# A change to a kernel

A Trainium2 kernel in Tile. Each change is traced through the code before it is run; then its result is given, and at the end why.

## The inputs

From the reference program:

~~~python
D_MODEL = 1024
BATCH = 1
SEQ = 1024
DEPTH = 2
MIX_W = D_MODEL
SSD_HEAD_DIM = 64
SSD_INNER = MIX_W // 2
SSD_HEADS = SSD_INNER // SSD_HEAD_DIM
SSD_GROUPS = 2
SSD_HPG = SSD_HEADS // SSD_GROUPS
SSD_STATE = 128
SSD_CONV_K = 4
SSD_CHUNK = 256
SSD_CONV_CH = SSD_INNER + 2 * SSD_GROUPS * SSD_STATE
SSD_PROJ_W = SSD_INNER + SSD_CONV_CH + SSD_HEADS
POOL_W = MIX_W // 4
POOL_WINDOWS = (2, 4, 8, 16)
POOL_GROUPS = len(POOL_WINDOWS)
POOL_CH = POOL_W // POOL_GROUPS
ATT_HEAD_DIM = 64
ATT_W = MIX_W - SSD_INNER - POOL_W
ATT_HEADS = ATT_W // ATT_HEAD_DIM
ATT_PATTERNS = ((128, 1), (512, 4), (2048, 16))
ATT_BLOCK = 128
ROT_DIM = ATT_HEAD_DIM // 4
ROPE_THETA = 500000.0
IN_W = SSD_PROJ_W + POOL_W + 3 * ATT_W
FFN_DIM = 2816
FFN_CONV_K = 3
NORM_EPS = 1e-6
kernel_name = "hybrid_ssd_pool_dilated_attn_trunk"
F32 = jnp.float32
_drawn_inputs = setup_inputs
def setup_inputs(seed: int = 0) -> dict:
    key = jax.random.key(seed)
    ks = jax.random.split(key, 24)
    nrm = lambda k, shape, scale: jax.random.normal(k, shape, F32) * scale
    dt = jnp.exp(jax.random.uniform(ks[9], (DEPTH, SSD_HEADS), F32) * (math.log(0.1) - math.log(0.001))
                 + math.log(0.001))
    return {
        "x": nrm(ks[0], (BATCH, SEQ, D_MODEL), 1.0),
        "c": nrm(ks[1], (BATCH, D_MODEL), 1.0),
        "positions": (jax.random.randint(ks[2], (BATCH, 1), 0, 1024, jnp.int32)
                      + jnp.arange(SEQ, dtype=jnp.int32)[None, :]),
        "ada_w": nrm(ks[3], (DEPTH, D_MODEL, 6 * D_MODEL), 0.5 * D_MODEL ** -0.5),
        "ada_b": nrm(ks[4], (DEPTH, 6 * D_MODEL), 0.02),
        "norm1_g": 1.0 + nrm(ks[5], (DEPTH, D_MODEL), 0.02),
        "w_in": nrm(ks[6], (DEPTH, D_MODEL, IN_W), D_MODEL ** -0.5),
        "ssd_conv_w": nrm(ks[7], (DEPTH, SSD_CONV_K, SSD_CONV_CH), SSD_CONV_K ** -0.5),
        "ssd_conv_b": nrm(ks[8], (DEPTH, SSD_CONV_CH), 0.02),
        "ssd_dt_bias": dt + jnp.log(-jnp.expm1(-dt)),
        "ssd_a_log": jnp.log(jax.random.uniform(ks[10], (DEPTH, SSD_HEADS), F32, 1.0, 16.0)),
        "ssd_d": 1.0 + nrm(ks[11], (DEPTH, SSD_HEADS), 0.02),
        "ssd_norm_g": 1.0 + nrm(ks[12], (DEPTH, SSD_INNER), 0.02),
        "pool_w": nrm(ks[13], (DEPTH, POOL_GROUPS, POOL_CH, POOL_CH), POOL_CH ** -0.5),
        "pool_scale": 1.0 + nrm(ks[14], (DEPTH, POOL_W), 0.02),
        "w_out": nrm(ks[15], (DEPTH, MIX_W, D_MODEL), MIX_W ** -0.5),
        "norm2_g": 1.0 + nrm(ks[16], (DEPTH, D_MODEL), 0.02),
        "ffn_up": nrm(ks[17], (DEPTH, D_MODEL, 2 * FFN_DIM), D_MODEL ** -0.5),
        "ffn_conv_w": nrm(ks[18], (DEPTH, FFN_CONV_K, 2 * FFN_DIM), FFN_CONV_K ** -0.5),
        "ffn_conv_b": nrm(ks[19], (DEPTH, 2 * FFN_DIM), 0.02),
        "ffn_down": nrm(ks[20], (DEPTH, FFN_DIM, D_MODEL), FFN_DIM ** -0.5),
        "final_g": 1.0 + nrm(ks[21], (D_MODEL,), 0.02),
    }
def setup_inputs(seed=0):
    import zlib
    import numpy as np
    out = dict(_drawn_inputs(seed))
    spreads = {}
    factors = {'norm1_g': 5.718,
     'ssd_conv_b': 29.745,
     'ssd_d': 64.0,
     'ssd_norm_g': 48.961,
     'pool_scale': 8.0,
     'norm2_g': 6.903,
     'ffn_conv_b': 7.22,
     'final_g': 7.428}
    for name, (base, spread) in spreads.items():
        noise = np.random.default_rng([zlib.crc32(name.encode()), seed]).standard_normal(out[name].shape)
        drawn = base * np.exp(spread * noise) if base else spread * noise
        out[name] = __import__('jax').numpy.asarray(drawn.astype(out[name].dtype))
    for name, factor in factors.items():
        out[name] = (out[name] * factor).astype(out[name].dtype)
    return out
~~~

## The kernel

This version passes the check below. Parts that the changes do not touch are left out, as marked.

~~~python
import math
from contextlib import ExitStack
import concourse.bass as bass
import concourse.tile as tile
from concourse import mybir
from concourse._compat import with_exitstack
F32 = mybir.dt.float32
F32R = mybir.dt.float32r
BF16 = mybir.dt.bfloat16
I32 = mybir.dt.int32
AF = mybir.ActivationFunctionType
ALU = mybir.AluOpType
AX = mybir.AxisListType
PSUM = bass.MemoryType.PSUM
T = 1024
D = 1024
L = 2
EPS = 1e-6
# ... lines 19 to 24 stand in the diff
_n = 0
for _k, _w in _COLS:
    _OFF[_k] = _n
    _n += _w
NPAR = _n
CH_B = (4, 8)
CH_C = (5, 9)
CH_XS = (6, 7, 10, 11)
# ... lines 33 to 35 left out
def tile_trunk(ctx, tc, xT_d, c_d, ck_d, adas_d, pos_d, par_d, fg_d, adaw_d, win_d, wv_d, poolw_d, wout_d, up_d, down_d, down4_d,
               cmask_d, crow_d, out_d):
    nc = tc.nc
    mm = nc.tensor.matmul
    dve = nc.vector
    act = nc.scalar
    const = ctx.enter_context(tc.tile_pool(name="const", bufs=1))
    hp = ctx.enter_context(tc.tile_pool(name="hp", bufs=16))
    iop = ctx.enter_context(tc.tile_pool(name="iop", bufs=16))
    p4p = ctx.enter_context(tc.tile_pool(name="p4p", bufs=3))
    p2p = ctx.enter_context(tc.tile_pool(name="p2p", bufs=3))
    rawp = ctx.enter_context(tc.tile_pool(name="rawp", bufs=2))
    whp = ctx.enter_context(tc.tile_pool(name="whp", bufs=4))
    wlp = ctx.enter_context(tc.tile_pool(name="wlp", bufs=4))
    smp = ctx.enter_context(tc.tile_pool(name="smp", bufs=2))
    psA = ctx.enter_context(tc.tile_pool(name="psA", bufs=2, space=PSUM))
    psB = ctx.enter_context(tc.tile_pool(name="psB", bufs=4, space=PSUM))
    drp = ctx.enter_context(tc.tile_pool(name="drp", bufs=1, space=bass.MemoryType.DRAM))
    nosync = mybir.DependencyInfo(mybir.DependencyClass.NoSync, mybir.DependencyReason.DATA)
    insync = mybir.DependencyInfo(mybir.DependencyClass.Sync, mybir.DependencyReason.DATA)
    def after(ins, dep, info=nosync):
        if dep is not None:
            tc.add_manual_dep(ins.ins, dep.ins.name, info, reason="order of the phases")
        return ins
    def ht(name):
# ... lines 61 to 68 stand in the diff
        return psA.tile([128, T], F32, tag="pa", name=name)
    def pb(name, tag):
        return psB.tile([128, 512], F32, tag=tag, name=name, bufs=2 if tag == "ps" else 1)
# ... lines 72 to 84 stand in the diff
    ccol = const.tile([128, 8], F32, name="ccol")
    par = [const.tile([128, NPAR], F32, name=f"par{l}") for l in range(L)]
    mod = [const.tile([128, 48], F32, name=f"mod{l}") for l in range(L)]
    mod2 = const.tile([128, 8], F32, name="mod2")
    acol = [const.tile([128, 16], F32, name=f"acol{l}") for l in range(L)]
    nc.gpsimd.memset(ones, 1.0)
# ... lines 91 to 97 left out
    def P(l, key, i=0, n=1):
# ... lines 99 to 113 left out
    C1 = 6.28125
# ... lines 115 to 117 left out
    dve.scalar_tensor_tensor(rr, kk_, -C2, rr, ALU.mult, ALU.add)
    dve.scalar_tensor_tensor(rr, kk_, -C3, rr, ALU.mult, ALU.add)
    PI_ = 3.1415925
    dve.tensor_scalar(rr, rr, PI_, -PI_, op0=ALU.min, op1=ALU.max)
    act.activation(trig[:, 1, :], rr, AF.Sin)
    dve.tensor_scalar(trig[:, 2, :], trig[:, 1, :], -1.0, None, op0=ALU.mult)
    dve.tensor_scalar(kk_, rr, math.pi / 2, -2 * math.pi, op0=ALU.is_gt, op1=ALU.mult)
# ... lines 125 to 130 stand in the diff
        for i in range(2):
            raw = rawp.tile([128, 528], F32, tag="raw", name="araw")
            r = raw[:, 0:512]
            nc.sync.dma_start(r, adaw_d[l, j, :, HALF[i]])
            dve.scalar_tensor_tensor(r, r, 1.0, cact[:, HALF[i]], ALU.mult, ALU.mult,
                                     accum_out=mod[l][:, j:j + 1] if i == 0 else mod2[:, j % 8:j % 8 + 1])
        if j % 8 == 7:
            s = slice(j - 7, j + 1)
            dve.tensor_tensor(mod[l][:, s], mod[l][:, s], mod2, op=ALU.add)
            ada_fin(l, j // 8, 0, 8)
# ... lines 141 to 147 left out
    def wcast(raw, n):
        hi = whp.tile([128, 528], F32R, tag="wh", name="whi")
        lo = wlp.tile([128, 528], F32R, tag="wl", name="wlo")
# ... lines 151 to 157 left out
    def table(dep):
        return after(nc.scalar.preload_act_table_set("natural_log_exp_and_others"), dep)
    def rstd_from(ss_ps, n, out, tmp, tab):
        after(act.activation(out, ss_ps, AF.Ln, bias=eps, scale=1.0 / n), tab)
        act.activation(out, out, AF.Exp, scale=-0.5)
        dve.scalar_tensor_tensor(tmp, out, -0.5 / n, out, ALU.mult, ALU.mult)
        dve.scalar_tensor_tensor(tmp, ss_ps, n * EPS, tmp, ALU.add, ALU.mult)
        dve.scalar_tensor_tensor(out, tmp, 1.5, out, ALU.add, ALU.mult)
# ... lines 166 to 184 stand in the diff
        act.activation(hi[k][:, hs], t, AF.Identity, bias=shc)
        dve.scalar_tensor_tensor(lo[k][:, hs], t, shc, hi[k][:, hs].bitcast(F32), ALU.add, ALU.subtract)
# ... lines 187 to 206 stand in the diff
        else:
            w, ps = chunk_w(src), pa(name)
            proj_half(w, ps, hi, lo, 0)
        proj_half(w, ps, hi, lo, 1)
# ... lines 211 to 217 stand in the diff
        act.copy(hi, raw)
        dve.tensor_tensor(lo, raw, hi.bitcast(F32), op=ALU.subtract)
        return cols(hi, lo, 4)
    def wraw(src, n):
        raw = rawp.tile([128, 528], F32, tag="raw", name="wraw")
        nc.sync.dma_start(raw[:, 0:n], src)
        return raw[:, 0:n]
    hh = htiles("h1")
    acc = p4("xacc")
    for k in range(8):
        if k == 0:
            act.activation(acc, x[k], AF.Square)
        else:
            sq = p4("xsq")
# ... lines 232 to 234 left out
    rs = p4("xrs")
    for hf in range(2):
        ps = pb("xps", ("pt", "po")[hf])
# ... lines 238 to 240 left out
    for hn in range(2):
# ... lines 242 to 244 left out
        for kk in range(4):
# ... lines 246 to 256 left out
        for k in range(hn * 4, hn * 4 + 4):
            raw = io("araw")
            nc.sync.dma_start(raw, adaw_d[0, k])
            dve.scalar_tensor_tensor(raw, raw, 1.0, cact, ALU.mult, ALU.mult, accum_out=mod[0][:, k:k + 1])
            ada_fin(0, 0, k, 1)
            t = p4("xt")
            act.activation(t, x[k], AF.Identity, scale=acol[0][:, k:k + 1], bias=mod[0][:, k:k + 1])
            act.copy(hh[0][k], t)
# ... lines 265 to 271 stand in the diff
    x_d = drp.tile([8, 128, T], F32, name="x_d")
    def mixer_start(l, hi, lo, wv):
        vs = [io(f"V{i}")[:].rearrange("p (b n) -> p b n", n=256) for i in range(2)]
        return {"l": l, "h": (hi, lo), "w": wv, "V": vs, "dt": sm("dtt", 64)}
    def vproj(st, blocks, tags):
        tiles = []
# ... lines 278 to 283 left out
        hi, lo = st["h"]
        for k in range(8):
            wh, wl = st["w"][k // 2]
            o = (k % 2) * 264
            for ps, b in zip(tiles, blocks):
                hc = hi[k][:, b * 128:(b + 1) * 128]
                lc = lo[k][:, b * 128:(b + 1) * 128]
# ... lines 291 to 293 left out
        for ps, b in zip(tiles, blocks):
            act.copy(st["V"][b // 4][:, b % 4, :], ps[:, 0:256])
            dve.tensor_tensor(st["dt"][:, b * 8:b * 8 + 8], ps[:, 256:264], P(st["l"], "dtb", 0, 8), op=ALU.add)
    def layer(l, hi, lo, end, st):
        nonlocal x
        cwh = sm("cwh", 40)
        dve.tensor_scalar(cwh, par[l][:, _OFF["cw"]:_OFF["cw"] + 40], 0.5, None, op0=ALU.mult)
# ... lines 301 to 325 stand in the diff
        qkproj(0)
        qkproj(1)
# ... lines 328 to 333 stand in the diff
        act.activation(u1, dtt, AF.Abs)
        act.activation(u1, u1, AF.Exp, scale=-1.0)
        dve.tensor_scalar(u2, u1, 1.0, None, op0=ALU.add)
        rc = sm("rc", 64)
        dve.reciprocal(rc, u2)
        act.activation(dtsp, u2, AF.Ln)
        dve.tensor_scalar(u2, u2, -1.0, None, op0=ALU.add)
        dve.tensor_tensor(u1, u1, u2, op=ALU.subtract)
        dve.tensor_tensor(u1, u1, rc, op=ALU.mult)
        dve.tensor_tensor(dtsp, dtsp, u1, op=ALU.add)
# ... lines 344 to 365 left out
        for hf in range(2):
            tp = pb("acsTp", "pt")
            for c in range(4):
                nc.tensor.transpose(tp[0:16, c * 128:c * 128 + 128], zf[:, hf * 4 + c, :], ident)
            act.copy(acsT[32 * hf:32 * hf + 16, :], tp[0:16, :])
        dt3 = dtsp[:].rearrange("p (b h) -> p b h", h=8)
        ds3 = dts[:].rearrange("p (b h) -> p b h", h=8)
        cd3 = cdec[:].rearrange("p (b h) -> p b h", h=8)
        def stack(j):
# ... lines 375 to 381 stand in the diff
                act.copy(kk[h][a], k[a])
# ... lines 383 to 439 stand in the diff
            act.activation(acc, ps, AF.Identity, bias=cwh[:, 32 + cc:33 + cc], scale=cwh[:, 24 + cc:25 + cc])
            for s in (1, 2, 3):
                w = cwh[:, (3 - s) * 8 + cc:(3 - s) * 8 + cc + 1]
                dve.scalar_tensor_tensor(acc[:, s:T], ps[:, 0:T - s], w, acc[:, s:T], ALU.mult, ALU.add)
            for hf in range(2):
                th = p2("th", "th", 2)
                act.activation(th, acc[:, HALF[hf]], AF.Tanh)
                dve.scalar_tensor_tensor(acc[:, HALF[hf]], th, 1.0, acc[:, HALF[hf]], ALU.add, ALU.mult)
            return acc
        def zsilu(j):
            ps = proj(win_d[l, CH_Z[j]], hi, lo, f"z{j}")
            z = io(f"z{j}")
            for hf in range(2):
                hs = HALF[hf]
                th = p2("th", "th", 2)
                act.activation(th, ps[:, hs], AF.Tanh, scale=0.5)
                dve.scalar_tensor_tensor(z[:, hs], th, 1.0, ps[:, hs], ALU.add, ALU.mult)
            return z
        def ssd_chunk(g, c, Bt, Ct, xs, H):
            cs = slice(c * 128, (c + 1) * 128)
            h4 = slice(g * 4, g * 4 + 4)
            pr = pb("pr", "ps")
# ... lines 462 to 481 left out
            for h in range(4):
                act.activation(L3[:, h], bc[:, h * 128:(h + 1) * 128], AF.Relu, scale=-1.0,
                               bias=acs[:, c * 8 + g * 4 + h:c * 8 + g * 4 + h + 1])
            if c > 0:
                for hh in range(2):
                    pp = slice(64 * hh, 64 * hh + 64)
                    act.activation(E3[pp], bc4[pp, :, hh], AF.Exp)
            act.activation(Lm, Lm, AF.Exp, scale=-1.0)
            dve.tensor_tensor(L3, L3, cb[:, 0:128].unsqueeze(1).to_broadcast([128, 4, 128]), op=ALU.mult)
            Hn = None
            if c < 7:
# ... lines 493 to 499 stand in the diff
                    hv = Hn[:].rearrange("p (h e) -> p h e", h=4)
                    dve.tensor_tensor(hv, H[:].rearrange("p (h e) -> p h e", h=4),
                                      cd3[:, c, h4].unsqueeze(2).to_broadcast([128, 4, 64]), op=ALU.mult)
                    dve.tensor_tensor(Hn, Hn, st[:, 0:256], op=ALU.add)
            Yp = pb("Yp", "po")
            for h in range(4):
                p0 = 64 * (h % 2)
# ... lines 507 to 516 left out
            for j in range(2):
                dve.scalar_tensor_tensor(xs[j][:, cs], xs[j][:, cs], P(l, "dsk", g * 2 + j), yo[:, j * 128:(j + 1) * 128],
                                         ALU.mult, ALU.add)
            return Hn
        def ssd_norm(g):
            Y = xs[2 * g:2 * g + 2]
            for j in range(2):
# ... lines 524 to 530 stand in the diff
                for j in range(2):
                    dve.scalar_tensor_tensor(Y[j][:, hs], Y[j][:, hs], P(l, "sng", g * 2 + j), rs, ALU.mult, ALU.mult)
                yield
        def split(src, h_, l_, halves=(0, 1)):
            for hf in halves:
                act.copy(h_[:, HALF[hf]], src[:, HALF[hf]])
                dve.tensor_tensor(l_[:, HALF[hf]], src[:, HALF[hf]], h_[:, HALF[hf]].bitcast(F32), op=ALU.subtract)
            return h_, l_
        def pool_in(cc):
            ps = proj(win_d[l, CH_U[cc]], hi, lo, f"u{cc}")
            u = io(f"u{cc}")
            act.copy(u, ps)
            return u
        def pool(cc, u):
            s = p4("ps0")
            act.copy(s[:, 0:1], u[:, 0:1])
            dve.tensor_tensor(s[:, 1:T], u[:, 1:T], u[:, 0:T - 1], op=ALU.add)
            def dbl(src, w, p0):
                o = p4("ps1")
                act.copy(o[p0:128, 0:w], src[p0:128, 0:w])
                dve.tensor_tensor(o[p0:128, w:T], src[p0:128, w:T], src[p0:128, 0:T - w], op=ALU.add)
                return o
            if cc == 0:
                res = [(s, 0), (dbl(s, 2, 64), 64)]
            else:
                s = dbl(s, 2, 0)
                s = dbl(s, 4, 0)
                res = [(s, 0), (dbl(s, 8, 64), 64)]
            for gi, (r, p0) in enumerate(res):
                w = (2, 4, 8, 16)[cc * 2 + gi]
                pp = slice(p0, p0 + 64)
                if gi == 0:
                    pd = p4("pd")
                dve.scalar_tensor_tensor(pd[pp], r[pp], 1.0 / w, u[pp], ALU.mult, ALU.subtract)
                e = sm("early", 16)
                dve.tensor_tensor(e[pp], r[pp, 0:16], crow[pp, 16 + cc * 16:32 + cc * 16], op=ALU.mult)
                dve.tensor_tensor(pd[pp, 0:16], e[pp], u[pp, 0:16], op=ALU.subtract)
            h_, l_ = ht("plh"), ht("pll")
            pw = smp.tile([128, 128], F32, tag="pw", name="pw", bufs=1)
            nc.scalar.dma_start(pw, poolw_d[l, cc])
            for hf in range(2):
                pp_ = pb("plp", "pt")
                mm(pp_, pw, pd[:, HALF[hf]], start=True, stop=True)
                sc = P(l, "psc", cc)
                act.activation(h_[:, HALF[hf]], pp_, AF.Identity, scale=sc)
                dve.scalar_tensor_tensor(l_[:, HALF[hf]], pp_, sc, h_[:, HALF[hf]].bitcast(F32), ALU.mult, ALU.subtract)
            return h_, l_
        todo = [p * 8 + k for p in (2, 4, 3) for k in range(8)] if l == 0 else []
        oT = [None, None]
        Bt, Ct, xs, z, us = [None] * 2, [None] * 2, [None] * 4, [None] * 4, [None] * 2
        def ssd(g):
            H = None
# ... lines 583 to 681 stand in the diff
            ps = proj(up_d[l, cc], h2, l2, name, begun.pop(0) if begun else None)
            acc = p4(name)
            act.activation(acc, ps, AF.Identity, bias=P(l, "fb", cc), scale=P(l, "fw", 88 + cc))
            for s in (1, 2):
                dve.scalar_tensor_tensor(acc[:, s:T], ps[:, 0:T - s], P(l, "fw", (2 - s) * 44 + cc), acc[:, s:T],
                                         ALU.mult, ALU.add)
            return acc
        for f in range(NFF):
# ... lines 690 to 697 left out
            if l == 0:
                for _ in range(3):
                    if todo:
                        ada_col(*todo.pop(0))
            gf = f // FG - 1
            if f % FG == FG - 1 and 0 <= gf < NDN:
# ... lines 704 to 711 stand in the diff
        return pb("dn", ("ps", "ps", "po")[cnt_[0] % 3])
    def accum_pair(src, m, gcol, l):
        mh, ml = zip(*m)
        w = wload(src[0], 512) + wload(src[1], 512)
# ... lines 716 to 725 stand in the diff
    def accum_quad(src, m, gcol, l):
        mh, ml = zip(*m)
# ... lines 728 to 768 stand in the diff
                vproj(nst, range(4), ("pa", "pa"))
                for ch in range(2):
                    w = [c for i in range(2) for c in wspare(wraw(win_d[n, ch, :, HALF[i]], 512), ch + i < 2)]
                    nst[ch] = (w, pa("qk0"))
# ... lines 773 to 782 stand in the diff
    m = np.zeros((2, 128, 1024), np.float32)
# ... lines 784 to 794 stand in the diff
    r[:48, 8:16] = (np.arange(48)[:, None] % 8 == np.arange(8)[None, :])
    for c in range(2):
        for g in range(2):
            w = (2, 4, 8, 16)[2 * c + g]
            r[64 * g:64 * g + 64, 16 + 16 * c:32 + 16 * c] = 1.0 / np.minimum(np.arange(1, 17), w)
    return m, r
def layout(i):
# ... lines 802 to 831 left out
    q0, k0, v0, u0 = 1800, 2056, 2312, 1544
    st = [q0, k0, q0 + 128, k0 + 128, 1024, 1280, 512, 640, 1152, 1408, 768, 896, 0, 128, 256, 384, u0, u0 + 128]
# ... lines 834 to 838 left out
    pw = np.zeros((L, 2, 128, 128), np.float32)
# ... lines 840 to 853 left out
def kernel(**inputs):
# ... lines 855 to 858 left out
    for name, v in layout(inputs).items():
        arrays[f"in_{name}"] = v
        args.append(nc.dram_tensor(f"in_{name}", v.shape, mybir.dt.from_np(v.dtype), kind="ExternalInput").ap())
    args.append(nc.dram_tensor(_OUT, (8, 128, T), F32, kind="ExternalOutput").ap())
# ... lines 863 to 867 left out
~~~

## The check

Each version is built for the chip and then run in the instruction-level simulator with its race detector on. The run must end, and the outputs must be finite and agree with the reference within bounds. A version can fail by a data race, a semaphore race, a deadlock, NaN or inf, wrong values, a read of memory that it has not written, or a refusal by the build. The simulator fills memory that was never written with NaN and refuses most reads of bytes that still belong to an earlier tile. Tile gives a tile its slot at its first write; tiles of one tag take their slots in the order in which the code first writes them, while other ready work may be reordered; a deadlock over slots is found when the kernel is built.

## Change 1, to the kernel above

~~~diff
--- before.py
+++ after.py
@@ -19,6 +19,11 @@
 NFF = 22
 FG = 2
 NDN = 9
+ADA = 2
+ORDER = ("B0 a2 C0 a3 X0 a3 X1 a5 z0 b2 s2 B1 b4 s4 z1 b4 s3 b3 C1 X2 X3 u0 t1 m2 u1 t1 p0 z2 t2 p1 z3 t2 o x q1 t1 q1 t1 "
+         "y n1 v0 n1 v1 q6")
+WP4 = 8 * 132
+CUTS = ((0, 512, 1024), (0, 512, 1024), (0, 512, 1024))
 _COLS = [("n1g", 8), ("n2g", 8), ("adab", 48), ("cw", 32), ("cb", 8), ("sng", 4), ("psc", 2),
          ("fw", 132), ("fb", 44), ("dsk", 4), ("dtb", 8), ("alog", 8)]
 _OFF = {}
@@ -61,8 +66,8 @@
         return hp.tile([128, T], F32R, tag="h", name=name)
     def io(name, dt=F32):
         return iop.tile([128, T], dt, tag="io", name=name)
-    def p4(name):
-        return p4p.tile([128, T], F32, tag="p4", name=name)
+    def p4(name, dt=F32, n=T):
+        return p4p.tile([128, WP4], dt, tag="p4", name=name)[:, 0:n]
     def p2(name, tag, bufs):
         return p2p.tile([128, 512], F32, tag=tag, name=name, bufs=bufs)
     def pa(name):
@@ -72,13 +77,14 @@
     def sm(name, n, tag=None, bufs=None):
         return smp.tile([128, n], F32, tag=tag or name, name=name, bufs=bufs or 1)
     HALF = (slice(0, 512), slice(512, 1024))
+    PARTS = [[slice(a, b) for a, b in zip(p, p[1:])] for p in CUTS]
     ident = const.tile([128, 128], F32, name="ident")
     tri = const.tile([128, 128], F32, name="tri")
     ones = const.tile([128, 128], F32, name="ones")
-    neg = const.tile([128, T], F32, name="neg")
+    neg = const.tile([128, 512], F32, name="neg")
     crow = const.tile([128, 48], F32, name="crow")
     sel = const.tile([48, 8], F32R, name="sel")
-    trig = const.tile([128, 3, 64], F32, name="trig")
+    trig = p2p.tile([128, 512], F32, tag="pt", name="trig", bufs=2)[:, 0:192].rearrange("p (i t) -> p i t", i=3)
     fg = const.tile([128, 8], F32, name="fg")
     eps = const.tile([128, 1], F32, name="eps")
     cact = const.tile([128, D], F32, name="cact")
@@ -125,6 +131,9 @@
     dve.scalar_tensor_tensor(rr, rr, math.pi / 2, kk_, ALU.add, ALU.add)
     dve.tensor_scalar(rr, rr, PI_, -PI_, op0=ALU.min, op1=ALU.max)
     act.activation(trig[:, 0, :], rr, AF.Sin)
+    trig_d = drp.tile([3, 8, T], F32, name="trig_d")
+    for i, t in ((0, 0), (1, 2), (2, 1)):
+        nc.scalar.dma_start(trig_d[i].rearrange("f (a t) -> (f a) t", t=64), trig[:, t, :])
     act.activation(ccol, ccol, AF.Silu)
     act.activation(cact, cact, AF.Silu)
     def ada_col(l, j):
@@ -166,19 +175,19 @@
     def square_add(acc, t, first):
         if first:
             return act.activation(acc, t, AF.Square)
-        sq = p2("sq", "nh", 3)
+        sq = p2("sq", "nh", 3)[:, 0:acc.shape[-1]]
         r = act.activation(sq, t, AF.Square)
         dve.tensor_tensor(acc, acc, sq, op=ALU.add)
         return r
     def rstd(acc, n, tab):
-        ps = pb("ssps", "pt")
+        w = acc.shape[-1]
+        ps = pb("ssps", "pt")[:, 0:w]
         mm(ps, ones, acc, start=True, stop=True)
-        rs = p2("rs", "nr", 2)
+        rs = p2("rs", "nr", 2)[:, 0:w]
         rstd_from(ps, n, rs, acc, tab)
         return rs
-    def modulate(l, which, k, hf, rs, hi, lo):
-        hs = HALF[hf]
-        t = p2("ht", "nh", 3)
+    def modulate(l, which, k, hs, rs, hi, lo):
+        t = p2("ht", "nh", 3)[:, 0:rs.shape[-1]]
         dve.scalar_tensor_tensor(t, x[k][:, hs], acol[l][:, which * 8 + k:which * 8 + k + 1], rs, ALU.mult, ALU.mult)
         j = (24 if which else 0) + k
         shc = mod[l][:, j:j + 1]
@@ -187,20 +196,19 @@
     def htiles(name):
         t = [(ht(f"{name}h"), ht(f"{name}l")) for _ in range(8)]
         return [a for a, _ in t], [b for _, b in t]
-    def gemm(ps, w, hi, lo, hf, kk, first=True, last=True):
+    def gemm(ps, w, hi, lo, s, kk):
         n = len(w)
         for i in range(n):
             (wh, wl), k = w[i], kk[i]
-            s = HALF[hf]
-            mm(ps, wh, hi[k][:, s], start=first and i == 0, stop=False)
+            mm(ps, wh, hi[k][:, s], start=i == 0, stop=False)
             mm(ps, wh, lo[k][:, s], start=False, stop=False)
-            mm(ps, wl, hi[k][:, s], start=False, stop=last and i == n - 1)
+            mm(ps, wl, hi[k][:, s], start=False, stop=i == n - 1)
     def cols(hi, lo, n):
         return [(hi[:, k * 128:(k + 1) * 128], lo[:, k * 128:(k + 1) * 128]) for k in range(n)]
     def chunk_w(src):
         return [w for hi, lo in wload(src, 512) for w in cols(hi, lo, 4)]
     def proj_half(w, ps, hi, lo, hf):
-        gemm(ps[:, HALF[hf]], w, hi, lo, hf, range(8))
+        gemm(ps[:, HALF[hf]], w, hi, lo, HALF[hf], range(8))
     def proj(src, hi, lo, name, begun=None):
         if begun:
             w, ps = begun
@@ -211,7 +219,7 @@
         return ps
     def wspare(raw, p4s):
         if p4s:
-            t = p4p.tile([128, T], F32R, tag="p4", name="wkeep")
+            t = p4("wkeep", F32R)
             hi, lo = t[:, 0:512], t[:, 512:1024]
         else:
             hi, lo = [p2p.tile([128, 512], F32R, tag="th", name="wkeep", bufs=2)[:] for _ in range(2)]
@@ -265,7 +273,7 @@
             dve.tensor_tensor(hh[1][k], t, hh[0][k].bitcast(F32), op=ALU.subtract)
     nc.scalar.dma_start(ident, cmask_d[0, :, 0:128])
     nc.scalar.dma_start(tri, cmask_d[0, :, 128:256])
-    nc.scalar.dma_start(neg, cmask_d[1])
+    nc.scalar.dma_start(neg, cmask_d[1, :, 0:512])
     nc.scalar.dma_start(fg, fg_d)
     nc.scalar.dma_start(par[1], par_d[1])
     act.copy(sel, crow[0:48, 8:16])
@@ -301,25 +309,30 @@
         x_src = [xT_d[k] if l == 0 else x_d[k] for k in range(8)]
         cosT = io("cosT")
         sinT = io("sinT")
-        nc.gpsimd.memset(cosT, 1.0)
-        nc.gpsimd.memset(sinT, 0.0)
-        for o in (0, 8, 64, 72):
-            nc.scalar.dma_start(cosT[o:o + 8, :], trig[:, 0, :])
-            nc.scalar.dma_start(sinT[o:o + 8, :], trig[:, 2 if o % 64 == 0 else 1, :])
+        for g in range(4):
+            for i in range(2):
+                nc.scalar.dma_start(cosT[16 * g + 8 * i:16 * g + 8 * i + 8], trig_d[0])
+            nc.scalar.dma_start(sinT[16 * g:16 * g + 16], trig_d[1:3].rearrange("s f t -> (s f) t"))
         qk = [None] * 4
         def qkproj(ch):
             ps = proj(win_d[l, ch], hi, lo, f"qk{ch}", st.get(ch))
             q = io(f"qk{ch}")
             act.copy(q, ps)
-            qs = p4("qs")
-            nc.gpsimd.memset(qs[0:80], 0.0)
-            for o in (0, 64):
-                nc.scalar.dma_start(qs[o:o + 8, :], q[o + 8:o + 16, :])
-                nc.scalar.dma_start(qs[o + 8:o + 16, :], q[o:o + 8, :])
-            dve.tensor_tensor(q[0:80], q[0:80], cosT[0:80], op=ALU.mult)
-            dve.tensor_tensor(qs[0:80], qs[0:80], sinT[0:80], op=ALU.mult)
-            dve.tensor_tensor(q[0:80], q[0:80], qs[0:80], op=ALU.add)
             qk[ch] = q
+        def rope(j):
+            R, Rs = p4("R"), p4("Rs")
+            at = [(t, slice(64 * h, 64 * h + 16), slice(32 * i + 16 * h, 32 * i + 16 * h + 16))
+                  for i, t in enumerate(qk[2 * j:2 * j + 2]) for h in range(2)]
+            for t, a, b in at:
+                nc.scalar.dma_start(R[b], t[a])
+            for t, a, b in at:
+                for i in range(2):
+                    nc.scalar.dma_start(Rs[b.start + 8 * i:b.start + 8 * i + 8], t[a.start + 8 - 8 * i:a.start + 16 - 8 * i])
+            dve.tensor_tensor(R[0:64], R[0:64], cosT[0:64], op=ALU.mult)
+            dve.tensor_tensor(Rs[0:64], Rs[0:64], sinT[0:64], op=ALU.mult)
+            dve.tensor_tensor(R[0:64], R[0:64], Rs[0:64], op=ALU.add)
+            for t, a, b in at:
+                nc.scalar.dma_start(t[a], R[b])
         if l == 0:
             st = mixer_start(l, hi, lo, wv0)
             vproj(st, range(8), ("ps", "ps", "pt", "po", "pa", "pa"))
@@ -328,6 +341,29 @@
         if l > 0:
             vproj(st, range(4, 8), ("ps", "ps", "pt", "po"))
         Vr, dtt = st["V"], st["dt"]
+        rope(0)
+        qkproj(2)
+        qkproj(3)
+        rope(1)
+        VX = io("VX")
+        vx = VX[:].rearrange("p (r n) -> p r n", r=4)
+        v_d = drp.tile([T, 256], F32, name=f"v_d{l}")
+        for i in range(2):
+            nc.scalar.dma_start(v_d[512 * i:512 * i + 512].rearrange("(b p) n -> p b n", p=128), Vr[i])
+        for hh in range(2):
+            heads = lambda t: t.rearrange("p (a h e) -> p a h e", h=2, e=64)[:, :, hh, :]
+            nc.scalar.dma_start(heads(VX[:]), heads(v_d[256 * hh:256 * hh + 512].rearrange("(q r) n -> q (r n)", r=4)))
+        def vdiag(j):
+            VY = io("VY")
+            vy = VY[:].rearrange("p (i r n) -> p i r n", i=2, r=4)
+            for hh in range(2):
+                pr = slice(64 * hh, 64 * hh + 64)
+                nc.gpsimd.memset(vy[pr, :, :, 64 - 64 * hh:128 - 64 * hh], 0.0)
+                for i in range(2):
+                    src = v_d[512 * i * (1 - hh):512 * i * (1 - hh) + 256].rearrange("(q r) n -> q r n", r=4)
+                    c = (2 * j + hh) * 64
+                    nc.scalar.dma_start(vy[pr, i, :, 64 * hh:64 * hh + 64], src[:, :, c:c + 64])
+            return vy
         dtsp = sm("dtsp", 64)
         u1 = sm("u1", 64)
         u2 = sm("u2", 64)
@@ -375,7 +411,7 @@
             q, k = qk[2 * j], qk[2 * j + 1]
             qq = [io(f"qq{h}", F32R) for h in range(2)]
             kk = [io(f"kk{h}", F32R) for h in range(2)]
-            ql = io("ql", F32R)
+            ql = [io(f"ql{h}", F32R) for h in range(2)]
             rows = (slice(0, 64), slice(64, 128))
             for h in range(2):
                 a, b = rows[h], rows[1 - h]
@@ -383,57 +419,108 @@
                 act.copy(qq[h][a], q[a])
                 act.copy(qq[h][b], q[a])
                 dve.tensor_tensor(kk[h][b], k[a], kk[h][a].bitcast(F32), op=ALU.subtract)
-                dve.tensor_tensor(ql[a], q[a], qq[h][a].bitcast(F32), op=ALU.subtract)
+                for c in (a, b):
+                    dve.tensor_tensor(ql[h][c], q[a], qq[h][c].bitcast(F32), op=ALU.subtract)
             return qq, kk, ql
+        def softmax(S, spans, stats, P):
+            nm = sm("nm", 4, bufs=3)
+            for c, (a, b, m, mx, ls) in enumerate(spans):
+                dve.tensor_tensor_reduce(P[:, a:b], S[:, a:b], neg[:, m:m + b - a], 1.0, -3e38, ALU.add, ALU.max, mx)
+            nv = nm[:, 0:len(spans)]
+            dve.tensor_scalar(nv if len(stats.shape) == 2 else nv.rearrange("p (t h) -> p t h", h=2), stats, -0.125, None,
+                              op0=ALU.mult)
+            for c, (a, b, m, mx, ls) in enumerate(spans):
+                act.activation(P[:, a:b], P[:, a:b], AF.Exp, bias=nm[:, c:c + 1], scale=0.125, accum_out=ls)
         def attention(j):
+            vy = vdiag(j)
             qq, kk, ql = stack(j)
+            OF, OT, OL = p4("OF", n=WP4), p4("OT", n=WP4), p4("OL", n=WP4)
+            of = OF.rearrange("p (r t c) -> p r t c", r=4, t=2)
+            ot = OT.rearrange("p (b c) -> p b c", b=8)
+            ol = OL.rearrange("p (b c) -> p b c", b=8)
+            qc = [t[:].rearrange("p (t q r) -> p t r q", t=2, r=4) for t in qq]
+            kc = [t[:].rearrange("p (q r) -> p r q", r=4) for t in kk]
+            lc = [t[:].rearrange("p (t q r) -> p t r q", t=2, r=4) for t in ql]
+            for r in range(4):
+                S = pb("S", "ps")
+                P = p2("P", "pm", 2)
+                spans = []
+                for t, (o, n) in enumerate(((0, 64), (128, 192))):
+                    for hh in range(2):
+                        a = o + n * hh
+                        mm(S[:, a:a + n], qc[hh][:, t, r, :], kc[hh][:, r, 0:n], start=True, stop=False)
+                        mm(S[:, a:a + n], lc[hh][:, t, r, :], kc[hh][:, r, 0:n], start=False, stop=True)
+                        spans.append((a, a + n, 256 + 64 * t, of[:, r, t, 128 + hh:129 + hh], of[:, r, t, 130 + hh:131 + hh]))
+                softmax(S, spans, of[:, r, :, 128:130], P)
+                tp = pb("PTp", "pt")
+                for c, b in enumerate((0, 256, 128, 384)):
+                    nc.tensor.transpose(tp[:, c * 128:c * 128 + 128], P[:, b:b + 128], ident)
+                PT = p2("PT", "pt", 2)
+                act.copy(PT, tp)
+                O = pb("O", "po")
+                mm(O[:, 0:128], PT[:, 0:128], vy[:, 0, r, :], start=True, stop=True)
+                mm(O[:, 128:256], PT[:, 128:256], vy[:, 1, r, :], start=True, stop=False)
+                for hh in range(2):
+                    c = (2 * j + hh) * 64
+                    mm(O[:, 128 + 64 * hh:192 + 64 * hh], PT[:, 256 + 128 * hh:384 + 128 * hh], vx[:, r, c:c + 64],
+                       start=False, stop=True)
+                act.copy(of[:, r, :, 0:128], O[:, 0:256].rearrange("p (t c) -> p t c", t=2))
+                yield
+            o_d = drp.tile([T, 132], F32, name=f"o_d{l}{j}")
+            for t in range(2):
+                nc.scalar.dma_start(o_d[512 * t:512 * t + 512].rearrange("(q r) c -> q r c", r=4), of[:, :, t, :])
+            nc.scalar.dma_start(ot, o_d[:].rearrange("(b p) c -> p b c", p=128))
+            for i in range(8):
+                k0, n = max(i - 1, 0) * 128, min(i + 1, 2) * 128
+                qs = slice(i * 128, i * 128 + 128)
+                S = pb("S", "ps")
+                P = p2("P", "pm", 2)
+                spans = []
+                for hh in range(2):
+                    a = n * hh
+                    mm(S[:, a:a + n], qq[hh][:, qs], kk[hh][:, k0:k0 + n], start=True, stop=False)
+                    mm(S[:, a:a + n], ql[hh][:, qs], kk[hh][:, k0:k0 + n], start=False, stop=True)
+                    spans.append((a, a + n, 256 - n, ol[:, i, 128 + hh:129 + hh], ol[:, i, 130 + hh:131 + hh]))
+                softmax(S, spans, ol[:, i, 128:130], P)
+                tp = pb("PTp", "pt")
+                for c in range(2 * n // 128):
+                    nc.tensor.transpose(tp[:, c * 128:c * 128 + 128], P[:, c * 128:c * 128 + 128], ident)
+                PT = p2("PT", "pt", 2)
+                act.copy(PT[:, 0:2 * n], tp[:, 0:2 * n])
+                O = pb("O", "po")
+                nb = n // 128
+                for hh in range(2):
+                    vc = (2 * j + hh) * 64
+                    for c in range(nb):
+                        b = i - nb + 1 + c
+                        mm(O[:, 64 * hh:64 * hh + 64], PT[:, (hh * nb + c) * 128:(hh * nb + c) * 128 + 128],
+                           Vr[b // 4][:, b % 4, vc:vc + 64], start=c == 0, stop=c == nb - 1)
+                act.copy(ol[:, i, 0:128], O[:, 0:128])
+                yield
+            M = sm("M", 16).rearrange("p (b h) -> p b h", h=2)
+            W = sm("W", 32).rearrange("p (i b h) -> p i b h", i=2, h=2)
+            Z = sm("Z", 32).rearrange("p (i b h) -> p i b h", i=2, h=2)
+            parts = (ol, ot)
+            dve.tensor_tensor(M, ol[:, :, 128:130], ot[:, :, 128:130], op=ALU.max)
+            for i, o in enumerate(parts):
+                dve.tensor_tensor(W[:, i], o[:, :, 128:130], M, op=ALU.subtract)
+            act.activation(W, W, AF.Exp, scale=0.125)
+            for i, o in enumerate(parts):
+                dve.tensor_tensor(Z[:, i], o[:, :, 130:132], W[:, i], op=ALU.mult)
+            dve.tensor_tensor(M, Z[:, 0], Z[:, 1], op=ALU.add)
+            dve.reciprocal(M, M)
+            for i, o in enumerate(parts):
+                dve.tensor_tensor(W[:, i], W[:, i], M, op=ALU.mult)
+                ov = o[:, :, 0:128].rearrange("p b (h e) -> p b h e", h=2)
+                dve.tensor_tensor(ov, ov, W[:, i].unsqueeze(3).to_broadcast([128, 8, 2, 64]), op=ALU.mult)
             oT[j] = io(f"oT{j}")
-            for i in range(8):
-                if i % 4 == 0:
-                    osb = p2("osb", "nr", 2)
-                O = pb("O", "po")
-                n = (i + 1) * 128
-                m0 = (7 - i) * 128
-                qs = slice(i * 128, i * 128 + 128)
-                np_ = (n + 511) // 512
-                for hh in range(2):
-                    pr = slice(64 * hh, 64 * hh + 64)
-                    vc = (2 * j + hh) * 64
-                    pt = p4("Pm")
-                    mx = sm("mx", 2, bufs=4)
-                    for s0 in range(0, n, 512):
-                        w = min(512, n - s0)
-                        S = pb("S", "ps")
-                        mm(S[:, 0:w], qq[hh][:, qs], kk[hh][:, s0:s0 + w], start=True, stop=False)
-                        mm(S[:, 0:w], ql[pr, qs], kk[hh][pr, s0:s0 + w], start=False, stop=True)
-                        dve.tensor_tensor_reduce(pt[:, s0:s0 + w], S[:, 0:w], neg[:, m0 + s0:m0 + s0 + w], 1.0, -3e38,
-                                                 ALU.add, ALU.max, mx[:, s0 // 512:s0 // 512 + 1])
-                    if np_ == 2:
-                        dve.tensor_tensor(mx[:, 0:1], mx[:, 0:1], mx[:, 1:2], op=ALU.max)
-                    mx = mx[:, 0:1]
-                    dve.tensor_scalar(mx, mx, -0.125, None, op0=ALU.mult)
-                    ls = sm("ls", 1, bufs=4)
-                    act.activation(pt[:, 0:n], pt[:, 0:n], AF.Exp, bias=mx, scale=0.125, accum_out=ls)
-                    dve.reciprocal(ls, ls)
-                    for b0 in range(0, i + 1, 4):
-                        nb = min(4, i + 1 - b0)
-                        tp = pb("PTp", "pt")
-                        for b in range(nb):
-                            nc.tensor.transpose(tp[:, b * 128:(b + 1) * 128],
-                                                pt[:, (b0 + b) * 128:(b0 + b + 1) * 128], ident)
-                        PT = p2("PT", "pt", 2)
-                        act.copy(PT[:, 0:nb * 128], tp[:, 0:nb * 128])
-                        for b in range(b0, b0 + nb):
-                            mm(O[:, 64 * hh:64 * hh + 64], PT[:, (b - b0) * 128:(b - b0 + 1) * 128],
-                               Vr[b // 4][:, b % 4, vc:vc + 64], start=b == 0, stop=b == i)
-                    o0 = (i % 4) * 128 + 64 * hh
-                    act.activation(osb[:, o0:o0 + 64], O[:, 64 * hh:64 * hh + 64], AF.Identity, scale=ls)
-                    yield
-                if i % 4 == 3:
-                    tp = pb("oTp", "pt")
-                    for b in range(4):
-                        nc.tensor.transpose(tp[:, b * 128:(b + 1) * 128], osb[:, b * 128:(b + 1) * 128], ident)
-                    act.copy(oT[j][:, HALF[i // 4]], tp)
+            for hf in range(2):
+                bs = slice(4 * hf, 4 * hf + 4)
+                dve.tensor_tensor(ol[:, bs, 0:128], ol[:, bs, 0:128], ot[:, bs, 0:128], op=ALU.add)
+                tp = pb("oTp", "pt")
+                for b in range(4):
+                    nc.tensor.transpose(tp[:, b * 128:(b + 1) * 128], ol[:, 4 * hf + b, 0:128], ident)
+                act.copy(oT[j][:, HALF[hf]], tp)
         def convsilu(ch, cc, name):
             ps = proj(win_d[l, ch], hi, lo, name)
             acc = io(name)
@@ -493,7 +580,7 @@
                 dve.tensor_tensor(xd[:, 1], xd[:, 0], ds3[:, c, h4].unsqueeze(2).to_broadcast([128, 4, 64]), op=ALU.mult)
                 st = pb("st", "pt")
                 mm(st[:, 0:256], cb[:, 128:256], xd[:, 1].rearrange("p h e -> p (h e)"), start=True, stop=True)
-                Hn = smp.tile([128, 256], F32, tag=f"H{g}", name=f"H{g}", bufs=2)
+                Hn = smp.tile([128, 256], F32, tag="H", name=f"H{g}", bufs=2)
                 if c == 0:
                     act.copy(Hn, st[:, 0:256])
                 else:
@@ -524,7 +611,7 @@
                 dve.scalar_tensor_tensor(Y[j], Y[j], 0.5, z[g * 2 + j], ALU.mult, ALU.mult)
             for hf in range(2):
                 hs = HALF[hf]
-                acc = p2("acc", "nr", 2)
+                acc = p2("acc", "nr", 2)[:]
                 for j in range(2):
                     sq = square_add(acc, Y[j][:, hs], j == 0)
                 rs = rstd(acc, 256, table(sq))
@@ -583,99 +670,56 @@
             for c in range(8):
                 H = ssd_chunk(g, c, Bt[g], Ct[g], xs[2 * g:2 * g + 2], H)
                 yield
-        def projections():
-            for ch in (2, 3):
-                qkproj(ch)
-                yield
-            for g in range(2):
+        def project(t):
+            g, i = int(t[1]), t[0]
+            if i == "B":
                 Bt[g] = convsilu(CH_B[g], 4 + g, f"B{g}")
-                yield
+            elif i == "C":
                 Ct[g] = convsilu(CH_C[g], 6 + g, f"C{g}")
-                yield
-                for j in (2 * g, 2 * g + 1):
-                    xs[j] = convsilu(CH_XS[j], j, f"xs{j}")
-                    yield
-                if g == 0:
-                    for j in (0, 1):
-                        z[j] = zsilu(j)
-                        yield
-            for cc in range(2):
-                us[cc] = pool_in(cc)
-                yield
-            for j in (2, 3):
-                z[j] = zsilu(j)
-                yield
+            elif i == "X":
+                xs[g] = convsilu(CH_XS[g], g, f"xs{g}")
+            elif i == "z":
+                z[g] = zsilu(g)
+            else:
+                us[g] = pool_in(g)
+            for _ in range(ADA):
+                if todo:
+                    ada_col(0, todo.pop(0))
         def take(it, n):
             for _ in range(n):
                 next(it, None)
-        gp = projections()
-        def fill():
-            next(gp, None)
-            for _ in range(2):
-                if todo:
-                    ada_col(0, todo.pop(0))
-        at = attention(0)
-        fill()
-        fill()
-        for _ in range(4):
-            take(at, 4)
-            fill()
-        take(at, 1)
-        at, sd = attention(1), ssd(0)
-        for r in range(8):
-            if r in (0, 2, 4):
-                fill()
-            take(at, 1)
-            take(sd, 1)
-        take(sd, 1)
-        for r in range(8):
-            if r in (0, 4):
-                fill()
-            take(at, 1)
-        take(at, 1)
-        fill()
-        sd = ssd(1)
+        steps = {"a": attention(0), "b": attention(1), "s": ssd(0), "t": ssd(1), "m": ssd_norm(0), "n": ssd_norm(1)}
         pl, x = [], []
-        aq = None
-        fill()
-        take(sd, 1)
-        take(ssd_norm(0), 2)
-        fill()
-        take(sd, 1)
-        pl.append(pool(0, us[0]))
-        fill()
-        take(sd, 2)
-        pl.append(pool(1, us[1]))
-        fill()
-        take(sd, 2)
-        sp = [split(o, ht("oh"), ht("ol")) for o in oT]
-        aq = accum_quad(wout_d[l, 0], pl + sp, 16, l)
-        for k in range(8):
-            t = io(f"xx{l}_{k}")
-            nc.scalar.dma_start(t, x_src[k])
-            x.append(t)
-        take(aq, 1)
-        take(sd, 1)
-        take(aq, 1)
-        take(sd, 1)
-        yh = [io("yh", F32R) for _ in range(4)]
-        yl = [io("yl", F32R) for _ in range(2)] + [ht("yl") for _ in range(2)]
-        for j in range(2):
-            split(xs[j], yh[j], yl[j])
-        sn = ssd_norm(1)
-        for hf in range(2):
-            take(sn, 1)
-            for j in (2, 3):
-                split(xs[j], yh[j], yl[j], (hf,))
-        take(aq, 6)
+        for t in ORDER.split():
+            if t[0] in "BCXzu":
+                project(t)
+            elif t[0] in steps:
+                take(steps[t[0]], int(t[1:]))
+            elif t == "x":
+                for k in range(8):
+                    x.append(io(f"xx{l}_{k}"))
+                    nc.scalar.dma_start(x[k], x_src[k])
+            elif t[0] == "p":
+                pl.append(pool(int(t[1]), us[int(t[1])]))
+            elif t == "o":
+                sp = [split(o, ht("oh"), ht("ol")) for o in oT]
+                steps["q"] = accum_quad(wout_d[l, 0], pl + sp, 16, l)
+            elif t == "y":
+                yh = [io("yh", F32R) for _ in range(4)]
+                yl = [io("yl", F32R) for _ in range(2)] + [ht("yl") for _ in range(2)]
+                for j in range(2):
+                    split(xs[j], yh[j], yl[j])
+            else:
+                for j in (2, 3):
+                    split(xs[j], yh[j], yl[j], (int(t[1]),))
         h2, l2 = htiles("h2")
         begun = []
         def first_up():
             for cc in (0, NFF):
                 begun.append((chunk_w(up_d[l, cc]), pa("up0")))
                 proj_half(*begun[-1], h2, l2, 0)
-        accum_last(wout_d[l, 1], list(zip(yh, yl)), 16, l, None,
-                   lambda k, hf, rs: modulate(l, 1, k, hf, rs, h2, l2), first_up)
+        accum_last(wout_d[l, 1], list(zip(yh, yl)), 16, l, None, PARTS[0],
+                   lambda k, hs, rs: modulate(l, 1, k, hs, rs, h2, l2), first_up)
         acts = []
         todo = [(0, 40 + k) for k in range(8)] + [(1, p * 8 + k) for p in (1, 0, 2, 4, 3, 5) for k in range(8)]
         def upconv(cc, name):
@@ -704,8 +748,8 @@
                 accum_pair(down_d[l, gf], acts[gf * FG:gf * FG + FG], 40, l)
         accum_last(down4_d[l], acts[NDN * FG:], 40, l, si, *end)
     cnt_ = [0]
-    def accum(ps, n, hf, gcol, l):
-        dve.scalar_tensor_tensor(x[n][:, HALF[hf]], ps, mod[l][:, gcol + n:gcol + n + 1], x[n][:, HALF[hf]],
+    def accum(ps, n, hs, gcol, l):
+        dve.scalar_tensor_tensor(x[n][:, hs], ps, mod[l][:, gcol + n:gcol + n + 1], x[n][:, hs],
                                  ALU.mult, ALU.add)
     def acc_ps():
         cnt_[0] += 1
@@ -716,10 +760,10 @@
         for n in range(8):
             wh, wl = w[n // 2]
             ws = [(wh[:, o:o + 128], wl[:, o:o + 128]) for o in ((n % 2) * 128, 256 + (n % 2) * 128)]
-            for hf in range(2):
+            for hs in HALF:
                 ps = acc_ps()
-                gemm(ps, ws, mh, ml, hf, range(2))
-                accum(ps, n, hf, gcol, l)
+                gemm(ps, ws, mh, ml, hs, range(2))
+                accum(ps, n, hs, gcol, l)
     def wquad(src, n, kept):
         raw = wraw(src[n], 512)
         return wspare(raw, n < 7) if kept and n > 3 else cols(*wcast(raw, 512), 4)
@@ -728,41 +772,44 @@
         for n in range(8):
             w = wquad(src, n, False)
             ps = pa("dq")
-            for hf in range(2):
-                gemm(ps[:, HALF[hf]], w, mh, ml, hf, range(4))
+            for hs in HALF:
+                gemm(ps[:, hs], w, mh, ml, hs, range(4))
             dve.scalar_tensor_tensor(x[n], ps, mod[l][:, gcol + n:gcol + n + 1], x[n], ALU.mult, ALU.add)
             yield
-    def accum_last(src, m, gcol, l, dep, then, early):
+    def accum_last(src, m, gcol, l, dep, parts, then, early):
         mh, ml = zip(*m)
         tab = table(dep)
-        w, rs = [], [None, None]
-        for hf in range(2):
-            acc = p2("acc", "nr", 2)
+        w, done = [], None
+        for hs in parts:
+            acc = p2("acc", "nr", 2)[:, 0:hs.stop - hs.start]
             for n in range(8):
-                if hf == 0:
+                if not done:
                     w.append(wquad(src, n, True))
-                else:
-                    then(n, 0, rs[0])
-                ps = acc_ps()
-                gemm(ps, w[n], mh, ml, hf, range(4))
-                accum(ps, n, hf, gcol, l)
-                square_add(acc, x[n][:, HALF[hf]], n == 0)
-            rs[hf] = rstd(acc, D, tab)
-        early()
+                elif early:
+                    then(n, *done)
+                ps = acc_ps()[:, 0:hs.stop - hs.start]
+                gemm(ps, w[n], mh, ml, hs, range(4))
+                accum(ps, n, hs, gcol, l)
+                square_add(acc, x[n][:, hs], n == 0)
+                if done and not early:
+                    then(n, *done)
+            done = hs, rstd(acc, D, tab)
+        if early:
+            early()
         for n in range(8):
-            then(n, 1, rs[1])
-    def final(k, hf, rs):
-        t = x[k][:, HALF[hf]]
+            then(n, *done)
+    def final(k, hs, rs):
+        t = x[k][:, hs]
         dve.scalar_tensor_tensor(t, t, fg[:, k:k + 1], rs, ALU.mult, ALU.mult)
-        nc.sync.dma_start(out_d[k, :, HALF[hf]], t)
+        nc.sync.dma_start(out_d[k, :, hs], t)
     st = {}
     for l in range(L):
         if l + 1 < L:
             nxt, nst = [], {}
-            def mod1(k, hf, rs):
+            def mod1(k, hs, rs):
                 if not nxt:
                     nxt.extend(htiles("h1"))
-                modulate(l + 1, 0, k, hf, rs, *nxt)
+                modulate(l + 1, 0, k, hs, rs, *nxt)
             def first_mixer():
                 n = l + 1
                 nst.update(mixer_start(n, *nxt, vweights(n)))
@@ -773,10 +820,10 @@
                     proj_half(*nst[ch], *nxt, 0)
                 for k in range(8):
                     nc.scalar.dma_start(x_d[k], x[k])
-            layer(l, *hh, (mod1, first_mixer), st)
+            layer(l, *hh, (PARTS[1], mod1, first_mixer), st)
             hh, st = nxt, nst
         else:
-            layer(l, *hh, (final, lambda: None), st)
+            layer(l, *hh, (PARTS[2], final, None), st)
 _OUT = "out_dram"
 def _constants():
     import numpy as np
@@ -784,11 +831,17 @@
     m[0, :, 0:128] = np.eye(128, dtype=np.float32)
     i = np.arange(128)
     m[0, :, 128:256] = (i[:, None] <= i[None, :]).astype(np.float32)
-    d = 896 + i[:, None] - np.arange(1024)[None, :]
-    n = ((d >= 0) & (d <= 128)).astype(np.float32)
+    d = 128 + i[:, None] - np.arange(256)[None, :]
+    n = ((d >= 0) & (d <= 128)).astype(np.float64)
     n += (d >= 0) & (d <= 512) & (d % 4 == 0)
     n += (d >= 0) & (d % 16 == 0)
-    m[1] = np.where(n > 0, 8.0 * np.log(np.maximum(n, 1.0).astype(np.float64)), -1e30)
+    fars = []
+    for t, w in ((0, 64), (1, 192)):
+        q, k = 128 * t + i[:, None], np.arange(w)[None, :]
+        c = (q - k <= 128).astype(np.float64) + ((q - k) % 4 == 0)
+        fars.append(np.where(q // 32 - k // 32 >= 2, c, 0.0))
+    n = np.concatenate([n] + fars, 1)
+    m[1, :, 0:512] = np.where(n > 0, 8.0 * np.log(np.maximum(n, 1.0)), -1e30)
     r = np.zeros((128, 48), np.float32)
     f = 500000.0 ** (-np.arange(0, 16, 2, dtype=np.float64) / 16)
     r[:, 0] = f.astype(np.float32)[i // 16]
~~~

### Trace

1. Hunks in order.
 - Constants `ADA`, `ORDER`, `WP4`, `CUTS` are added. `p4` tiles become 1056 columns wide, 3 slots.
 - `neg` shrinks to 512 columns. `trig` moves from `const` to the `pt` tag of `p2p` and goes out to DRAM tile `trig_d`.
 - `modulate`, `gemm`, `accum*`, `final` take slices instead of half numbers.
 - `wspare` takes its tile through `p4`.
 - `cosT`/`sinT` are filled from `trig_d`; `rope(j)` replaces the per-chunk rotation; all four `qk` chunks come before attention.
 - `VX` (`io`), `v_d` (DRAM) and `vdiag`'s `VY` (`io`) are new.
 - `stack` makes two `ql` tiles instead of one.
 - `attention` has 4 far steps and 8 near steps, with `OF`, `OT`, `OL` in `p4` and `o_d` in DRAM.
 - Tags `H0`/`H1` become one tag `H` with 2 slots.
 - `ORDER` drives the phases; `_constants` gets new masks.

2. `trig_d`. Rows 0, 1, 2 receive `trig` 0, 2, 1: cos, −sin, sin. The view `(f a) t` has 8·16 = 128 rows, and partition p holds frequency `f[i // 16]`, which matches. `trig_d[1:3]` as `(s f) t` gives 16 rows, −sin then sin, into `sinT[16g:16g+16]`. Four groups cover partitions 0–63, and `rope` reads exactly `[0:64]`. All bytes are written before they are read.

3. `rope`. For tile i and head h, `b` starts at 32i+16h, so the four pieces fill 0–63. `Rs` row 0–7 of a piece takes `t[a.start+8:a.start+16]`, and row 8–15 takes `t[a.start:a.start+8]`. Products with −sin, then sin, give the rotation. Two of three `p4` slots are in use.

4. Far attention columns: do the probabilities meet the right values? Span t=0 occupies columns 0–63 and 64–127; span t=1 occupies 128–319 and 320–511. Transposed block 256 holds head 0 keys 128–191 and head 1 keys 0–63. `vdiag` with i=1 uses source start 512·(1−hh): row 512 (key 128·4) for head 0 and row 0 for head 1. Blocks 128 and 384 hold head 0 keys 0–127 and head 1 keys 64–191; `VX` starts at rows 0 and 256. All agree. The memset covers the opposite 64 columns, so `VY` is fully written.

5. PSUM flags in `O`. `O[:, 0:128]` is one complete matmul. `O[:, 128:256]` then opens with start, and the two 64-column additions follow without start. The Trainium skill (PSUM page) says a first-matmul flag clears bits over the bank, not data; the first half is already finished and does not accumulate again, so it keeps its values.

6. Does `p4` with 3 slots hold `OF`, `OT`, `OL`? `attention(0)` yields 4+8 = 12 times; `a2 a3 a3 a5` is 13 resumptions, so it ends before `b2`. `b2 b4 b4 b3` is also 13 and ends before `p0`, the next `p4` user. `convsilu` and `zsilu` use `io` and `p2`. It fits.

7. Tag `H`. `s2 s4 s3` is 9 resumptions against 8 yields, so `ssd(0)` has ended before `t1`. The two generators' `H` tiles are not interleaved, and 2 slots serve one chain.

8. Can the `io` tag, `bufs=16`, hold what is live? First at `stack(0)`: V0, V1, qk0–3, VX, B0 are 8 (`cosT`, `sinT` end with `rope(1)`). Then VY, kk0, qq0, ql0, kk1, qq1, ql1 make 15, within 16.
 After the stack qk0 and qk1 are released: 13. C0 makes 14. At `a3` the far loop ends (5 resumptions, 4 far yields), so VY goes: 13. X0 and X1 make 15. At the end of `attention(0)` its six stacked tiles are released: V0, V1, qk2, qk3, VX, B0, C0, X0, X1 = 9, then oT0 = 10. `z0` makes 11.

9. `b2` from those 11. VY is 12. In `stack(1)` the first writes go kk0 (13), qq0 (14), ql0 (15), kk1 (16). qq1 needs a seventeenth. Does something go first? `dve.tensor_tensor(kk[h][b], k[a], kk[h][a]...)` for h=1 needs only qk3 and kk1 and is qk3's last read. It is not a first write, so it may run ahead; qk3 is released and qq1 takes its slot. Live again 16: V0, V1, qk2, VX, B0, C0, X0, X1, oT0, z0, VY, kk0, qq0, ql0, kk1, qq1.

10. Now `ql1`: `dve.tensor_tensor(ql[h][c], q[a], qq[h][c]..., op=ALU.subtract)`. It reads qk2, so qk2 cannot be released before ql1 is written. Each other holder is tested:
 - VY, VX, kk*, qq*, ql0, V0, V1 are read by `attention(1)`, where every `S` needs `lc[hh]` for hh=1, which is ql1. `softmax` waits for both heads, so the far loop cannot complete at r=0.
 - oT0 is read only at token `o`, far later.
 - z0, X0, X1 are needed through `ssd_norm(0)` (`m2`).
 - B0 and C0 are read by all chunks of `ssd(0)`. Could `s2` and later be taken early? Its `pr` is tag `ps`, first written after the four far `S` tiles in code order; the two `ps` slots are held by `S` tiles waiting for ql1. No.
 So no holder can go without ql1, and ql1 has no slot.

11. Is this count forced? The earlier version had no VX or VY and one `ql`: at its second stack, V0, V1, qk2, qk3, B0, C0, X0, X1, oT0, z0 are 10, plus 5 = 15. The new one adds VX, VY and one ql, giving 18 nominal, 17 after qk3's early release. Unprinted lines could only add `io` holders. `iop` stays at `bufs=16`; no hunk touches it.

12. Remaining places. `accum_last` with `early=None` runs `then(n, *done)` after the second part's use of the same n, touching other columns; fine. `neg[:, m:m + b - a]` stays in 0–512: 256+192+64 = 512 at the end. `P[:, a:b]` covers all columns transposed: far t=0 0–127, t=1 128–511. No further fault appears.

13. Weighing. Masks, layouts and DRAM trips close. The certain fault is the `io` tag: at `stack(1)` in layer 0 the 17th simultaneously live tile, `ql1`, waits for a slot that only its own completion can lead to freeing. That circular wait precedes any numerical matter, so a slot deadlock found at the build is expected.

Verdict before the run: it deadlocks (chance of passing: 10 in 100).

### Result

The version deadlocked.

~~~text
DeadlockException: Deadlock detected!
Tile pw_3351 (needed by I-3352, InstDMACopy from kernel.py::657) is waiting for a slot of tag 'pw' (without tag= or offset=, a tile's tag is its name) of pool 'smp' (bufs=1); all of that tag's slots are held by pw_3166.
Tile cwh_9681 (needed by I-9682, InstTensorScalarPtr from kernel.py::308) is waiting for a slot of tag 'cwh' (without tag= or offset=, a tile's tag is its name) of pool 'smp' (bufs=1); all of that tag's slots are held by cwh_369.
Tile pr_1848 (needed by I-1849, InstMatmult from kernel.py::549) is waiting for a slot of tag 'ps' of pool 'psB' (bufs=2); all of that tag's slots are held by S_1782, S_1815.
Tile ql1_1766 (needed by I-1777, InstTensorTensor from kernel.py::423) is waiting for a slot of tag 'io' of pool 'iop' (bufs=16); all of that tag's slots are held by B0_1007, C0_1185, V0_385, V1_386, VX_896, VY_1754, kk0_1763, kk1_1764, oT0_1659, qk2_810, ql0_1765, qq0_1761, qq1_1762, xs0_1360, xs1_1519, z0_1735.
Tile C1_2643 (needed by I-2644, InstMatmult from kernel.py::203) is waiting for a slot of tag 'pa' of pool 'psA' (bufs=2); all of that tag's slots are held by B1_1937, z1_2305.
Tile araw_2874 (needed by I-2875, InstDMACopy from kernel.py::143) is waiting for a slot of tag 'raw' of pool 'rawp' (bufs=2); all of that tag's slots are held by wraw_2802, wraw_2808.
Tile whi_2804 (needed by I-2806, InstTensorCopy from kernel.py::160) is waiting for a slot of tag 'wh' of pool 'whp' (bufs=4); all of that tag's slots are held by whi_2633, whi_2639, whi_2720, whi_2726.
If the tiles on a line above must be live at the same time, raise bufs= for their tag or give some of them another tag.
  line 916, in kernel: with tile.TileContext(nc) as tc:
~~~

## Trying a fix

Steps 9 and 10 found this fault. The message's `ql1_1766` waits for tag 'io' with `bufs=16`, and its sixteen holders, `z0_1735` and `qk2_810` among them, are the set counted there. A repair can spare one slot before `stack(1)`; `z0` is first read in `m2`.

~~~diff
--- before.py
+++ after.py
@@ -21,5 +21,5 @@
 NDN = 9
 ADA = 2
-ORDER = ("B0 a2 C0 a3 X0 a3 X1 a5 z0 b2 s2 B1 b4 s4 z1 b4 s3 b3 C1 X2 X3 u0 t1 m2 u1 t1 p0 z2 t2 p1 z3 t2 o x q1 t1 q1 t1 "
+ORDER = ("B0 a2 C0 a3 X0 a3 X1 a5 b2 s2 B1 b4 z0 s4 z1 b4 s3 b3 C1 X2 X3 u0 t1 m2 u1 t1 p0 z2 t2 p1 z3 t2 o x q1 t1 q1 t1 "
          "y n1 v0 n1 v1 q6")
 WP4 = 8 * 132
~~~

Without `z0`, `ql1` is the sixteenth `io` tile once qk3 goes. The stack's end frees qk2, leaving 15; B1 makes 16. The far loop ends in `b4` and frees VY and VX: 14. Then z0 and z1 reach 16 again, and `s3` and `b3` free many. The projection count before `m2` and `q1` is unchanged. The remaining risk is an `io` tile in an unprinted line of `ssd_chunk`, or a numerical or build fault that the deadlock hid. Chance of passing: 77 in 100.

The patched version stopped with an error in the simulator.

~~~text
RuntimeError: I-1089: start=False matmul into O_1085 outside an open accumulation group in that PSUM bank (none started, already stopped, or the data belongs to another group): missing start=True?
~~~

### A second try, on top of the first

The first fault is gone: the build found no deadlock over slots, and a fault that it hid now shows. I-1089 is a matmul with start=False into `O_1085`. Counted from that tile's number, I-1086 is likely the matmul into `O[:, 0:128]`, I-1087 the one into `O[:, 128:256]` with `start=True, stop=False`, I-1088 and I-1089 the two `vx` matmuls. The change gives both `start=False, stop=True`, so the one for hh=0 closes the single group opened over 128 columns, and hh=1 adds to a closed group. Step 5 looked only at the flag that clears. The repair can supply one opening and one closing per group. Splitting the `vy` matmul by head does so over exactly equal columns, as the near loop's groups already are; no other printed matmul group closes twice.

~~~diff
--- before.py
+++ after.py
@@ -460,7 +460,8 @@
                 O = pb("O", "po")
                 mm(O[:, 0:128], PT[:, 0:128], vy[:, 0, r, :], start=True, stop=True)
-                mm(O[:, 128:256], PT[:, 128:256], vy[:, 1, r, :], start=True, stop=False)
                 for hh in range(2):
                     c = (2 * j + hh) * 64
+                    mm(O[:, 128 + 64 * hh:192 + 64 * hh], PT[:, 128:256], vy[:, 1, r, 64 * hh:64 * hh + 64],
+                       start=True, stop=False)
                     mm(O[:, 128 + 64 * hh:192 + 64 * hh], PT[:, 256 + 128 * hh:384 + 128 * hh], vx[:, r, c:c + 64],
                        start=False, stop=True)
~~~

Each head's 64 columns now open with the `vy` product and close with the `vx` product before the next head opens, so no start=False matmul meets a closed group. The start for head 1 clears bits over the bank, but columns 0 to 191 are complete and keep their data. The sums are the same, and no tile is added. What remains is a later fault that the stop hid: a race, or wrong values in the masks or the merge, which the count above found sound. Chance of passing: 82 in 100.

The patched version passed the check.

The run confirms that both reported faults are gone in the check; the patched version was not run on a chip. The patch cures the deadlock and, for the check, the closed group; the sums stay as intended. It gives up z0's projection ahead of `b2` and splits one `vy` matmul into two. The second try says too much in calling the masks and the merge found sound: no step of the trace works through the mask values or the merge, and it is the passing run that tests them. A larger `bufs=` for `iop` is another place for the first, untried and with its space unshown.

## Why change 1 failed

The deciding rule for the deadlock is that a tile takes its slot at its first write, as the check states, and gives it back only after its last use. Before the change, 10 live tiles plus 5 from the second `stack` made 15 of 16, so no circular wait could form; `VX`, `VY` and the second `ql` used up that margin.

The second fault's rule comes from the simulator's message: a start=False matmul like those here needs, in the simulator, an accumulation group still open in its PSUM bank; in this kernel the stop=True for hh=0, over part of the group's columns, had already closed it. The earlier code opened and closed each head's columns of `O` in turn. The Trainium skill (PSUM page) says that the last-matmul flag has no observable effect on the hardware, so this stop is the simulator's rule and not a wrong sum. The second patch therefore only quiets the check: in the unsplit form, too, both `vx` matmuls would add to columns that the `vy` matmul had just written.

On a chip. The build stops while the instructions are being ordered, so no program exists and nothing reaches a chip.

The trace in hindsight. The forecast of a deadlock was right, by the real cause, and steps 8 to 10 decided it: their sixteen holders are those of the message, including qk3's early release.

Step 10 is false in one clause: "first written after the four far `S` tiles in code order". `b2` resumes twice, so two `S` tiles, r = 0 and 1, precede `pr`. The conclusion stands.

Step 5 is right about the data and the clearing flag, but passed over the two closing flags. Step 12's "No further fault appears" is false for that reason: the deadlock hid the second fault. The result settles step 11's doubt about unprinted `io` holders: none appears. The values in steps 2 to 5 and 12 were first tested by the patched version, whose outputs agree within the bounds.

To carry over. When a change adds tiles to a shared tag or moves a generator's first resumption, list the tag's live tiles at each first write, and check that the tile left without a slot is not one that every holder's release depends on. When one matmul opens a group over several column ranges, check its closing flags as well as its opening one.
